# A change to a kernel

A Trainium2 kernel in Tile. Each change is traced through the code before it is run; then its result is given, and at the end why.

## The inputs

From the reference program:

~~~python
D_MODEL = 1024
BATCH = 1
SEQ = 512
DEPTH = 1
MEM_LEN = 256
EPS = 1e-6
MLA_HEADS = 8
MLA_NOPE = 64
MLA_ROPE = 32
MLA_V = 64
MLA_Q_RANK = 384
MLA_KV_RANK = 256
ROPE_THETA = 10000.0
Q_BLOCK = 128
ML_HEADS = 8
ML_DK = 64
ML_DV = 64
ML_CHUNK = 64
CONV_WIDTH = 5
MEM_HEADS = 4
MEM_HEAD_DIM = 128
MLA_WIDTH = MLA_HEADS * MLA_V
ML_WIDTH = ML_HEADS * ML_DV
MEM_WIDTH = MEM_HEADS * MEM_HEAD_DIM
N_BRANCH = 3
BRANCH_WIDTH = 512
N_ML_GATES = 4 * ML_HEADS
N_IN = N_BRANCH * D_MODEL + MLA_Q_RANK + MLA_KV_RANK + MLA_ROPE + 3 * ML_WIDTH + N_ML_GATES + MEM_WIDTH
D_FF = -(-8 * D_MODEL // (3 * 256)) * 256
kernel_name = "hybrid_mla_mlstm_memory_gated_block"
~~~

The reference program's inputs, by name, type and shape:

~~~text
x: float32 [1, 512, 1024]
mem: float32 [1, 256, 1024]
positions: int32 [1, 512]
g_mix: float32 [1, 1024]
w_in: float32 [1, 1024, 5824]
mla_g_q: float32 [1, 384]
mla_g_kv: float32 [1, 256]
mla_w_uq: float32 [1, 384, 8, 96]
mla_w_uk: float32 [1, 256, 8, 64]
mla_w_uv: float32 [1, 256, 8, 64]
ml_conv_w: float32 [1, 5, 512]
ml_w_q: float32 [1, 8, 64, 64]
ml_w_k: float32 [1, 8, 64, 64]
ml_gate_bias: float32 [1, 4, 8]
ml_g_head: float32 [1, 512]
mem_g: float32 [1, 1024]
mem_w_kv: float32 [1, 1024, 1024]
w_branch: float32 [1, 3, 512, 1024]
w_out: float32 [1, 1024, 1024]
g_ffn: float32 [1, 1024]
w_ffn_gate: float32 [1, 1024, 2816]
w_ffn_up: float32 [1, 1024, 2816]
w_ffn_down: float32 [1, 2816, 1024]
g_final: float32 [1024]
~~~

## The kernel

This version passes the check below.

~~~python
from contextlib import ExitStack
from itertools import chain
import numpy as np
import concourse.bass as bass
import concourse.tile as tile
from concourse import mybir
from concourse.masks import make_identity
from concourse._compat import with_exitstack
F32 = mybir.dt.float32
F32R = mybir.dt.float32r
I32 = mybir.dt.int32
AF = mybir.ActivationFunctionType
ALU = mybir.AluOpType
AX = mybir.AxisListType
PSUM = bass.MemoryType.PSUM
P = 128
S = 512
NT = S // P
D = 1024
KD = D // P
DFF = 2816
NF = DFF // P
MEM = 256
NMT = MEM // P
QR = 384
KVR = 256
EPS = 1e-6
MLA_SCALE = 96 ** -0.5
MEM_SCALE = 128 ** -0.5
NEG = -1.0e30
MAGIC = 12582912.0
TWO_PI = 2.0 * np.pi
def _parts(value, bits, count):
    out = []
    rest = np.longdouble(value)
    for _ in range(count):
        m, e = np.frexp(float(rest))
        q = np.floor(m * 2.0 ** bits) / 2.0 ** bits * 2.0 ** int(e)
        out.append(float(q))
        rest = rest - np.longdouble(q)
    return out
_LPI = np.longdouble("6.283185307179586476925286766559005768")
BIG_PARTS = _parts(_LPI * 4096, 7, 7)
PI_PARTS = _parts(_LPI, 12, 3)
@with_exitstack
def block_kernel(ctx, tc, x, mem, pos, inv, g_mix, mem_g, g_ffn, g_final, g_q, g_kv, gate_bias,
                 g_head, conv_w, w_zt, w_kt, w_vm, w_uq, w_uk, w_uv, w_qk,
                 w_br, w_out, w_fg, w_fu, w_fd, out):
    nc = tc.nc
    mm = nc.tensor.matmul
    V = nc.vector
    A = nc.scalar
    const = ctx.enter_context(tc.tile_pool(name="const", bufs=1))
    stage = ctx.enter_context(tc.tile_pool(name="stage", bufs=1))
    ident = const.tile([P, P], F32, name="ident")
    make_identity(nc, ident)
    mhalf = const.tile([P, 32], F32, name="mhalf")
    nc.gpsimd.memset(mhalf, -0.5)
    ones = const.tile([P, P], F32, name="ones")
    nc.gpsimd.memset(ones, 1.0)
    def bcast_rows(t, src):
        nc.gpsimd.dma_start(out=t, in_=src.partition_broadcast(P))
    def split(hi, lo, src, scale=None):
        if scale is None:
            A.activation(hi, src, AF.Copy)
            V.tensor_tensor(out=lo, in0=src, in1=hi, op=ALU.subtract)
        else:
            A.activation(hi, src, AF.Copy, scale=scale)
            V.scalar_tensor_tensor(out=lo, in0=src, scalar=scale, in1=hi, op0=ALU.mult, op1=ALU.subtract)
    def wload(src, n=1024, raw=None, into=None):
        if raw is None:
            raw = stage.tile([P, 1024], F32, name="raw", tag="raw", bufs=2)[:, :n]
            nc.sync.dma_start(out=raw, in_=src)
        hi, lo = into or [stage.tile([P, 1024], F32R, name=nm, tag=nm, bufs=3)[:, :n] for nm in ("w_hi", "w_lo")]
        split(hi, lo, raw)
        return hi, lo
    def mm3(ps, terms, start=True, stop=True):
        n = len(terms)
        for i, (wh, wl, ah, al) in enumerate(terms):
            mm(ps, wh, ah, start=start and i == 0, stop=False)
            mm(ps, wh, al, start=False, stop=False)
            mm(ps, wl, ah, start=False, stop=stop and i == n - 1)
    def bank(pool):
        return pool.tile([P, 512], F32, name=pool.name, tag=pool.name)
    def rsqrt_mean(pool, ss, n, count, tag):
        v = pool.tile([P, n], F32, name=f"{tag}_v", tag=f"{tag}_v", bufs=2)
        V.tensor_scalar(out=v, in0=ss, scalar1=1.0 / count, scalar2=EPS, op0=ALU.mult, op1=ALU.add)
        r = pool.tile([P, n], F32, name=f"{tag}_r", tag=f"{tag}_r", bufs=2)
        nc.gpsimd.tensor_tensor(out=r, in0=v, in1=mhalf[:, :n], op=ALU.pow)
        return r
    def transpose_split(pp, src, nk, hi, lo, t):
        for k0 in range(0, nk, 4):
            n = min(4, nk - k0)
            tp = pp.tile([P, 512], F32, name=pp.name, tag=pp.name)
            for k in range(n):
                nc.tensor.transpose(tp[:, k * P:(k + 1) * P], src[:, (k0 + k) * P:(k0 + k + 1) * P], ident)
            tv = tp[:, :n * P].rearrange("p (k c) -> p k c", k=n)
            split(hi[:, k0:k0 + n, t * P:(t + 1) * P], lo[:, k0:k0 + n, t * P:(t + 1) * P], tv)
    with ExitStack() as mix:
        base = tc.alloc_tile_pool(name="base", bufs=1, side="right")
        pg = tc.alloc_tile_pool(name="pg", bufs=2, space=PSUM)
        psc = tc.alloc_tile_pool(name="psc", bufs=2, space=PSUM)
        ptp = tc.alloc_tile_pool(name="ptp", bufs=2, space=PSUM)
        ppv = tc.alloc_tile_pool(name="ppv", bufs=2, space=PSUM)
        h_hi = base.tile([P, KD, S], F32R, name="h_hi")
        h_lo = base.tile([P, KD, S], F32R, name="h_lo")
        kraw = base.tile([64, S], F32, name="kraw")
        cs = base.tile([P, NT, 64], F32, name="cs")
        ccol = base.tile([P, NT, 2, 32], F32, name="ccol")
        em = base.tile([P, NT, 2, 32], F32, name="em")
        convw = base.tile([P, 4, 5], F32, name="convw")
        gh2 = base.tile([P, 4], F32, name="gh2")
        bias_t = base.tile([P, 1], F32, name="bias_t")
        gq_t = base.tile([P, 3], F32, name="gq_t")
        gkv_t = base.tile([P, 2], F32, name="gkv_t")
        dpool = ctx.enter_context(tc.tile_pool(name="dpool", bufs=1, space=bass.MemoryType.DRAM))
        a_dr = dpool.tile([8, NT, 640], F32, name="a_dr")
        def gemm_t(ps, wh, wl, nk, ah, al, w0=0):
            mm3(ps, [(wh[:, w0 + k * P:w0 + (k + 1) * P], wl[:, w0 + k * P:w0 + (k + 1) * P],
                      ah[:, k], al[:, k]) for k in range(nk)])
        Z_MISC, Z_ML, Z_CKV, Z_CQ, Z_GATE = 4, 5, 17, 19, 22
        def z_tile(idx):
            wh, wl = wload(w_zt[idx])
            ps = bank(pg)
            gemm_t(ps, wh, wl, KD, h_hi, h_lo)
            return ps
        def alloc_o(pool, name):
            return (pool.tile([P, 4, S], F32R, name=f"{name}_hi", tag="o_hi"),
                    pool.tile([P, 4, S], F32R, name=f"{name}_lo", tag="o_lo"))
        def gate(order, m, th):
            A.activation(th, z_tile(Z_GATE + order * 8 + m), AF.Tanh, scale=0.5)
            return th
        def gates(order, held):
            tiles = [o1.tile([P, 4, S], F32, name=f"th_{tag}", tag=tag) for tag in ("o_hi", "o_lo")]
            for m in range(KD):
                held[m] = gate(order, m, tiles[m // 4][:, m % 4])
                yield
        def merge_branch(order, b, o_hi, o_lo, ths):
            def gate_step(m):
                if m < KD and m not in ths:
                    ths[m] = gate(order, m, gpool.tile([P, S], F32, name="th", tag="th", bufs=3))
                    yield
            yield from gate_step(0)
            for m in range(KD):
                yield from gate_step(m + 1)
                if m % 2 == 0:
                    wb = wload(w_br[b, m // 2])
                th = ths.pop(m)
                pj = bank(pg)
                gemm_t(pj, wb[0], wb[1], 4, o_hi, o_lo, w0=(m % 2) * 512)
                if order == 0:
                    V.scalar_tensor_tensor(out=merged[:, m], in0=th, scalar=1.0, in1=pj, op0=ALU.add, op1=ALU.mult)
                else:
                    V.scalar_tensor_tensor(out=th, in0=th, scalar=1.0, in1=pj, op0=ALU.add, op1=ALU.mult)
                    nc.gpsimd.tensor_tensor(out=merged[:, m], in0=merged[:, m], in1=th, op=ALU.add)
                if order == 2:
                    split(mg_hi[:, m], mg_lo[:, m], merged[:, m], scale=0.5)
                yield
        o0 = tc.alloc_tile_pool(name="o0", bufs=1, side="right")
        mp = tc.alloc_tile_pool(name="memp", bufs=1, side="right")
        k_hi = mp.tile([P, 4, MEM], F32R, name="k_hi")
        k_lo = mp.tile([P, 4, MEM], F32R, name="k_lo")
        v_hi = mp.tile([P, NMT, 512], F32R, name="v_hi")
        v_lo = mp.tile([P, NMT, 512], F32R, name="v_lo")
        lf = tc.alloc_tile_pool(name="mlf", bufs=1)
        vhs, kls = [], []
        for i in range(2):
            vh = lf.tile([P, NT, 2, 66], F32R, name=f"vh{i}")
            vhs.append(vh)
            kls.append([lf.tile([P, S], F32R, name=f"klo{i}{u}") for u in range(2)])
        up = lf.tile([P, S + 4], F32, name="up")
        def prepare():
            for dst, src in ((bias_t, gate_bias), (convw, conv_w), (gh2, g_head), (gq_t, g_q), (gkv_t, g_kv)):
                nc.sync.dma_start(out=dst, in_=src)
            V.tensor_scalar(out=gh2, in0=gh2, scalar1=0.5, scalar2=None, op0=ALU.mult)
            nc.gpsimd.memset(up, 0.0)
            for i in range(2):
                nc.gpsimd.memset(vhs[i].rearrange("p t h c -> p (t h) c")[:, :, 64:66].bitcast(F32), 1.0)
                nc.gpsimd.memset(kls[i][0][64:128].bitcast(F32), 0.0)
                nc.gpsimd.memset(kls[i][1][0:64].bitcast(F32), 0.0)
        fronts = {}
        def front(pr):
            klo, vh = kls[pr % 2], vhs[pr % 2]
            ps = z_tile(Z_ML + 3 * pr)
            A.activation(up[:, 2:2 + S], ps, AF.Copy)
            acc = lf.tile([P, S], F32, name="acc", tag="acc", bufs=1)
            V.tensor_scalar(out=acc, in0=up[:, 0:S], scalar1=convw[:, pr, 0:1], scalar2=None, op0=ALU.mult)
            for j in range(1, 5):
                V.scalar_tensor_tensor(out=acc, in0=up[:, j:j + S], scalar=convw[:, pr, j:j + 1], in1=acc,
                                       op0=ALU.mult, op1=ALU.add)
            yield
            ps = z_tile(Z_ML + 3 * pr + 1)
            vt = lf.tile([P, S], F32, name="vt", tag="vt", bufs=1)
            A.activation(vt, ps, AF.Copy)
            tp = bank(ptp)
            for t in range(NT):
                nc.tensor.transpose(tp[:, t * P:(t + 1) * P], vt[:, t * P:(t + 1) * P], ident)
            vl = lf.tile([P, NT, 2, 64], F32R, name="vl", tag="vl", bufs=2)
            split(vh[:, :, :, 0:64], vl, tp.rearrange("p (t h c) -> p t h c", t=NT, h=2))
            th = lf.tile([P, S], F32, name="cth", tag="cth", bufs=1)
            A.activation(th, acc, AF.Tanh, scale=0.5)
            V.scalar_tensor_tensor(out=acc, in0=th, scalar=1.0, in1=acc, op0=ALU.add, op1=ALU.mult)
            c_hi = lf.tile([P, S], F32R, name="c_hi", tag="c_hi", bufs=1)
            c_lo = lf.tile([P, S], F32R, name="c_lo", tag="c_lo", bufs=1)
            split(c_hi, c_lo, acc, scale=0.5)
            wh, wl = wload(w_qk[pr], n=256)
            psq = bank(psc)
            mm3(psq, [(wh[:, 0:P], wl[:, 0:P], c_hi, c_lo)])
            psk = bank(psc)
            mm3(psk, [(wh[:, P:2 * P], wl[:, P:2 * P], c_hi, c_lo)])
            qs_, kh_ = [], []
            for u in range(2):
                own = slice(u * 64, (u + 1) * 64)
                oth = slice((1 - u) * 64, (2 - u) * 64)
                q2 = lf.tile([P, S], F32R, name="q2", tag=f"q2{u}", bufs=2)
                k2 = lf.tile([P, S], F32R, name="k2", tag=f"k2{u}", bufs=2)
                A.activation(q2[own], psq[own], AF.Copy)
                V.tensor_tensor(out=q2[oth], in0=psq[own], in1=q2[own], op=ALU.subtract)
                A.activation(k2[own], psk[own], AF.Copy, scale=0.125)
                A.activation(k2[oth], psk[own], AF.Copy, scale=0.125)
                V.scalar_tensor_tensor(out=klo[u][own], in0=psk[own], scalar=0.125, in1=k2[own],
                                       op0=ALU.mult, op1=ALU.subtract)
                qs_.append(q2)
                kh_.append(k2)
            yield
            ps = z_tile(Z_ML + 3 * pr + 2)
            tho = lf.tile([P, S], F32, name="tho", tag="tho", bufs=2)
            A.activation(tho, ps, AF.Tanh, scale=0.5)
            fronts[pr] = (qs_, kh_, klo, vh, vl, tho)
            yield
        with tc.tile_pool(name="xp", bufs=1) as xp:
            mt_hi = xp.tile([P, KD, MEM], F32R, name="mt_hi")
            mt_lo = xp.tile([P, KD, MEM], F32R, name="mt_lo")
            gx_t = xp.tile([P, KD], F32, name="gx_t")
            mg_t = xp.tile([P, KD], F32, name="mg_t")
            def load_x(src, t, eng):
                xt = xp.tile([P, D], F32, name="xt", tag="xt", bufs=6)
                eng.dma_start(out=xt, in_=src[t * P:(t + 1) * P, :])
                return xt
            nc.scalar.dma_start(out=mg_t, in_=mem_g)
            nc.scalar.dma_start(out=gx_t, in_=g_mix)
            mxs = [load_x(mem, t, nc.sync) for t in range(NMT)]
            wvs = [wload(w_vm[c]) for c in range(2)]
            raws, xs = {}, []
            for c in range(2, 4):
                raws[c] = xp.tile([P, 1024], F32, name=f"vraw{c}")
                nc.sync.dma_start(out=raws[c], in_=w_vm[c])
                xs.append(load_x(x, c - 2, nc.sync))
            xs += [load_x(x, t, nc.sync) for t in range(2, NT)]
            for k0 in range(0, KD, 2):
                tp = bank(ptp if k0 % 4 else pg)
                for k in range(2):
                    for t in range(NMT):
                        c0 = k * MEM + t * P
                        nc.tensor.transpose(tp[:, c0:c0 + P], mxs[t][:, (k0 + k) * P:(k0 + k + 1) * P], ident)
                for k in range(2):
                    split(mt_hi[:, k0 + k], mt_lo[:, k0 + k], tp[:, k * MEM:(k + 1) * MEM], scale=mg_t[:, k0 + k:k0 + k + 1])
            rm = xp.tile([P, NMT], F32, name="rm")
            for t in range(NMT):
                junk = xp.tile([P, D], F32, name="junk", tag="junk", bufs=1)
                ss = xp.tile([P, 1], F32, name="ss", tag="ss", bufs=2)
                A.activation(junk, mxs[t], AF.Square, accum_out=ss)
                V.tensor_copy(rm[:, t:t + 1], rsqrt_mean(xp, ss, 1, D, "n"))
            for t in range(NT):
                junk = xp.tile([P, D], F32, name="junk", tag="junk", bufs=1)
                ss = xp.tile([P, 1], F32, name="ss", tag="ss", bufs=2)
                A.activation(junk, xs[t], AF.Square, accum_out=ss)
                r = rsqrt_mean(xp, ss, 1, D, "n")
                if t % 2:
                    A.activation(xs[t], xs[t], AF.Copy, scale=r)
                else:
                    V.tensor_scalar(out=xs[t], in0=xs[t], scalar1=r, scalar2=None, op0=ALU.mult)
            vps = [bank(psc) for _ in range(NMT)]
            for c in range(4):
                wh, wl = wvs[c] if c < 2 else wload(w_vm[c], raw=raws[c])
                for t in range(NMT):
                    ts = slice(t * P, (t + 1) * P)
                    mm3(vps[t], [(mt_hi[:, 2 * c + k, ts], mt_lo[:, 2 * c + k, ts],
                                  wh[:, k * 512:(k + 1) * 512], wl[:, k * 512:(k + 1) * 512]) for k in range(2)],
                        start=c == 0, stop=c == 3)
            rbc = xp.tile([P, MEM], F32, name="rbc")
            tp = bank(pg)
            for t in range(NMT):
                rb = xp.tile([P, P], F32, name="rb", tag="rb", bufs=2)
                V.tensor_scalar(out=rb, in0=ones, scalar1=rm[:, t:t + 1], scalar2=None, op0=ALU.mult)
                nc.tensor.transpose(tp[:, t * P:(t + 1) * P], rb, ident)
            A.activation(rbc, tp[:, :MEM], AF.Copy)
            for t in range(NMT):
                split(v_hi[:, t], v_lo[:, t], vps[t], scale=rm[:, t:t + 1])
            for h in range(4):
                for k in (2 * h, 2 * h + 1):
                    tp = bank(ptp)
                    for t in range(NT):
                        nc.tensor.transpose(tp[:, t * P:(t + 1) * P], xs[t][:, k * P:(k + 1) * P], ident)
                    split(h_hi[:, k], h_lo[:, k], tp, scale=gx_t[:, k:k + 1])
                wh, wl = wload(w_kt[h])
                ps = bank(pg)
                gemm_t(ps[:, :MEM], wh, wl, KD, mt_hi, mt_lo)
                kf = xp.tile([P, MEM], F32, name="kf", tag="kf", bufs=2)
                V.tensor_tensor(out=kf, in0=ps[:, :MEM], in1=rbc, op=ALU.mult)
                split(k_hi[:, h], k_lo[:, h], kf)
            prepare()
        def gate_chain():
            fp = mq
            G, F = slice(64, 96), slice(96, 128)
            t1 = fp.tile([P, S], F32, name="t1")
            t2 = fp.tile([P, S], F32, name="t2")
            t3 = fp.tile([P, S], F32, name="t3")
            gi = fp.tile([P, S], F32, name="gi")
            ps = z_tile(Z_MISC)
            A.activation(kraw, ps[0:64], AF.Copy)
            V.tensor_scalar(out=gi[64:128], in0=ps[64:128], scalar1=bias_t[64:128], scalar2=None, op0=ALU.add)
            yield
            V.scalar_tensor_tensor(out=t1[F], in0=gi[F], scalar=-1.0, in1=gi[F], op0=ALU.mult, op1=ALU.max)
            A.activation(t1[F], t1[F], AF.Exp, scale=-1.0)
            V.tensor_scalar(out=t2[F], in0=t1[F], scalar1=1.0, scalar2=None, op0=ALU.add)
            A.activation(t3[F], t2[F], AF.Ln)
            V.scalar_tensor_tensor(out=t2[F], in0=t2[F], scalar=-1.0, in1=t1[F], op0=ALU.add, op1=ALU.subtract)
            V.tensor_tensor(out=t3[F], in0=t3[F], in1=t2[F], op=ALU.subtract)
            lg, zero = t1, t2
            V.scalar_tensor_tensor(out=lg[G], in0=gi[F], scalar=0.0, in1=t3[F], op0=ALU.min, op1=ALU.subtract)
            nc.gpsimd.memset(zero[G], 0.0)
            yield
            for d in range(2):
                rev = slice(None, None, -1 if d else 1)
                mrow = fp.tile([P, S], F32, name="mrow", tag="mrow", bufs=1)
                V.tensor_tensor_scan(out=mrow[G, rev], data0=lg[G, rev], data1=gi[G, rev],
                                     initial=NEG, op0=ALU.add, op1=ALU.max)
                crow = fp.tile([P, S], F32, name="crow", tag="crow", bufs=1)
                hs = slice(64 + 8 * d, 72 + 8 * d)
                for j in range(NT):
                    js = slice(j * P, (j + 1) * P)
                    r0, r1 = (0, (j + 1) * P) if d else (j * P, S)
                    nf = S - j * P
                    c0, c1 = (nf, 640) if d else (0, nf)
                    brel = fp.tile([P, S], F32, name="brel", tag="brel", bufs=2)
                    bv = brel[:, r0:r1]
                    V.tensor_tensor_scan(out=bv[G, rev], data0=lg[:, r0:r1][G, rev], data1=zero[G, 0:r1 - r0],
                                         initial=0.0, op0=ALU.add, op1=ALU.add)
                    V.tensor_tensor(out=crow[G, js], in0=gi[G, js], in1=brel[G, js], op=ALU.subtract)
                    V.tensor_tensor(out=bv[G], in0=bv[G], in1=mrow[G, r0:r1], op=ALU.subtract)
                    nc.gpsimd.dma_start(out=a_dr[:, j, c0:c1], in_=brel[hs, r0:r1])
                    if j % 2:
                        yield
                for src, dst in ((crow, ccol), (mrow, em)):
                    tp = bank(ptp)
                    for t in range(NT):
                        nc.tensor.transpose(tp[:, t * 32:(t + 1) * 32], src[G, t * P:(t + 1) * P], ident[G, G])
                    tv = tp[:, :NT * 32].rearrange("p (t r) -> p t r", t=NT)
                    if src is crow:
                        A.activation(dst[:, :, d], tv, AF.Copy)
                    else:
                        A.activation(dst[:, :, d], tv, AF.Exp, scale=-1.0)
                yield
        om_hi, om_lo = alloc_o(o0, "om")
        def rope_angles():
            pos_i = mq.tile([P, NT], I32, name="pos_i")
            nc.gpsimd.dma_start(out=pos_i, in_=pos)
            inv_b = mq.tile([P, 16], F32, name="inv_b")
            bcast_rows(inv_b, inv)
            pos_f = mq.tile([P, NT], F32, name="pos_f")
            V.tensor_copy(pos_f, pos_i)
            def small(name):
                return mq.tile([P, NT, 16], F32, name=name)
            ang = small("ang")
            V.tensor_tensor(out=ang, in0=pos_f.unsqueeze(2).to_broadcast([P, NT, 16]),
                            in1=inv_b.unsqueeze(1).to_broadcast([P, NT, 16]), op=ALU.mult)
            def nearest(dst, src, c):
                V.tensor_scalar(out=dst, in0=src, scalar1=c, scalar2=MAGIC, op0=ALU.mult, op1=ALU.add)
                V.tensor_scalar(out=dst, in0=dst, scalar1=-MAGIC, scalar2=None, op0=ALU.add)
            def take(dst, k, c, src):
                V.scalar_tensor_tensor(out=dst, in0=k, scalar=-c, in1=src, op0=ALU.mult, op1=ALU.add)
            kh, kl, r_, t_ = small("kh"), small("kl"), small("r_"), small("t_")
            nearest(kh, ang, float(1.0 / (4096 * TWO_PI)))
            take(r_, kh, BIG_PARTS[0], ang)
            take(r_, kh, BIG_PARTS[1], r_)
            take(r_, kh, BIG_PARTS[2], r_)
            take(t_, kh, BIG_PARTS[3], r_)
            take(t_, kh, BIG_PARTS[4], t_)
            nearest(kl, t_, float(1.0 / TWO_PI))
            take(r_, kl, PI_PARTS[0], r_)
            take(r_, kh, BIG_PARTS[3], r_)
            take(r_, kh, BIG_PARTS[4], r_)
            take(r_, kl, PI_PARTS[1], r_)
            take(r_, kh, BIG_PARTS[5], r_)
            take(r_, kh, BIG_PARTS[6], r_)
            take(r_, kl, PI_PARTS[2], r_)
            nearest(kl, r_, float(1.0 / TWO_PI))
            for c in PI_PARTS:
                take(r_, kl, c, r_)
            V.tensor_scalar(out=r_, in0=r_, scalar1=3.1415925, scalar2=-3.1415925, op0=ALU.min, op1=ALU.max)
            V.scalar_tensor_tensor(out=t_, in0=r_, scalar=-1.0, in1=r_, op0=ALU.mult, op1=ALU.max)
            half_pi = mq.tile([P, 1], F32, name="half_pi")
            nc.gpsimd.memset(half_pi, float(np.pi / 2))
            c2, s2 = cs[:, :, 0:32], cs[:, :, 32:64]
            for u in range(2):
                A.activation(c2[:, :, u * 16:(u + 1) * 16], t_, AF.Sin, bias=half_pi, scale=-1.0)
            A.activation(s2[:, :, 0:16], r_, AF.Sin, scale=-1.0)
            A.activation(s2[:, :, 16:32], r_, AF.Sin)
            yield
        def mem_units():
            pss = {0: z_tile(0)}
            for h in range(4):
                q_hi = mq.tile([P, S], F32R, name="q_hi", tag="q_hi", bufs=2)
                q_lo = mq.tile([P, S], F32R, name="q_lo", tag="q_lo", bufs=2)
                split(q_hi, q_lo, pss[h], scale=MEM_SCALE)
                if h < 3:
                    pss[h + 1] = z_tile(h + 1)
                pt_hi = mq.tile([P, NMT, S], F32R, name="pt_hi", tag="pt_hi", bufs=1)
                pt_lo = mq.tile([P, NMT, S], F32R, name="pt_lo", tag="pt_lo", bufs=1)
                for half in range(2):
                    pn = []
                    for q in range(2):
                        qs = slice((2 * half + q) * P, (2 * half + q + 1) * P)
                        sc = bank(psc)
                        mm3(sc[:, :MEM], [(q_hi[:, qs], q_lo[:, qs], k_hi[:, h], k_lo[:, h])])
                        pn.append(softmax_rows(nc, mq, sc[:, :MEM], MEM, 4))
                    tp = bank(ptp)
                    for mt in range(NMT):
                        for q in range(2):
                            nc.tensor.transpose(tp[:, mt * 256 + q * P:mt * 256 + (q + 1) * P],
                                                pn[q][:, mt * P:(mt + 1) * P], ident)
                    hs = slice(half * 256, (half + 1) * 256)
                    split(pt_hi[:, :, hs], pt_lo[:, :, hs], tp.rearrange("p (m c) -> p m c", m=NMT))
                    if half == 0:
                        yield
                pv = bank(ppv)
                mm3(pv, [(v_hi[:, mt, h * P:(h + 1) * P], v_lo[:, mt, h * P:(h + 1) * P], pt_hi[:, mt], pt_lo[:, mt])
                         for mt in range(NMT)])
                split(om_hi[:, h], om_lo[:, h], pv)
                yield
        def head(pr, u, hn):
            qs_, kh_, klo, vh, vl, _ = fronts[pr]
            h = 2 * pr + u
            pvs = [bank(ppv) for _ in range(2)]
            st = {}
            def make(j):
                e = lp.tile([P, 640], F32, name="e", tag="e", bufs=3)
                nc.sync.dma_start(out=e, in_=a_dr[h, j].partition_broadcast(P))
                sc = bank(psc)
                js = slice(j * P, (j + 1) * P)
                mm(sc, kh_[u][:, js], qs_[u], start=True, stop=False)
                mm(sc, klo[u][:, js], qs_[u], start=False, stop=True)
                nf = S - j * P
                for d, c0, n, t0 in ((0, 0, nf, j * P), (1, nf, (j + 1) * P, 0)):
                    row = d * 8 + h
                    A.activation(e[:, c0:c0 + n], e[:, c0:c0 + n], AF.Exp, bias=ccol[:, j, d, row:row + 1])
                    dg = e[:, 0:P] if d == 0 else e[:, 640 - P:640]
                    sgn = 1 if d == 0 else -1
                    nc.gpsimd.affine_select(out=dg, in_=dg, pattern=[[sgn, P]], compare_op=ALU.is_ge,
                                            fill=0.0, base=0, channel_multiplier=-sgn)
                    V.tensor_tensor(out=e[:, c0:c0 + n], in0=e[:, c0:c0 + n], in1=sc[:, t0:t0 + n], op=ALU.mult)
                s_hi = lp.tile([P, 640], F32R, name="s_hi", tag="s_hi", bufs=2)
                s_lo = lp.tile([P, 640], F32R, name="s_lo", tag="s_lo", bufs=2)
                split(s_hi, s_lo, e)
                st[j] = (s_hi, s_lo, nf)
            def use(j, d, first, last):
                s_hi, s_lo, nf = st[j]
                c0, n, t0 = (0, nf, j * P) if d == 0 else (nf, (j + 1) * P, 0)
                pv = pvs[d]
                mm(pv[0:66, t0:t0 + n], vh[:, j, u], s_hi[:, c0:c0 + n], start=first, stop=False)
                mm(pv[0:64, t0:t0 + n], vl[:, j, u], s_hi[:, c0:c0 + n], start=False, stop=False)
                mm(pv[0:66, t0:t0 + n], vh[:, j, u], s_lo[:, c0:c0 + n], start=False, stop=last)
            make(0)
            make(3)
            use(0, 0, True, False)
            use(3, 1, True, False)
            use(0, 1, False, False)
            use(3, 0, False, False)
            make(1)
            make(2)
            use(1, 0, False, False)
            use(1, 1, False, False)
            use(2, 0, False, True)
            use(2, 1, False, True)
            yield
            hh = []
            for d in range(2):
                nt_ = lp.tile([66, S], F32, name="nt_", tag="nt_", bufs=2)
                A.activation(nt_, pvs[d][0:66], AF.Copy)
                tp = bank(ptp)
                for t in range(NT):
                    nc.tensor.transpose(tp[:, t * 66:(t + 1) * 66], nt_[:, t * P:(t + 1) * P], ident[0:66, 0:66])
                tv = tp[:, :NT * 66].rearrange("p (t c) -> p t c", t=NT)
                dn = lp.tile([P, NT], F32, name="dn", tag="dn", bufs=2)
                V.tensor_copy(dn, tv[:, :, 64])
                V.scalar_tensor_tensor(out=dn, in0=dn, scalar=-1.0, in1=dn, op0=ALU.mult, op1=ALU.max)
                V.tensor_tensor(out=dn, in0=dn, in1=em[:, :, d, d * 8 + h], op=ALU.max)
                V.reciprocal(dn, dn)
                ht = lp.tile([P, NT, 64], F32, name="ht", tag="ht", bufs=2)
                V.tensor_tensor(out=ht, in0=tv[:, :, 0:64], in1=dn.unsqueeze(2).to_broadcast([P, NT, 64]), op=ALU.mult)
                hh.append(ht)
            V.tensor_tensor(out=hn[:, :, u], in0=hh[0], in1=hh[1], op=ALU.add)
            yield
        def finish_pair(pr, hn, o_hi, o_lo):
            tho = fronts[pr][5]
            sq = lp.tile([P, NT * 2, 64], F32, name="sq", tag="sq", bufs=1)
            hv = hn.rearrange("p t u c -> p (t u) c")
            A.activation(sq, hv, AF.Square)
            ss = lp.tile([P, 8], F32, name="ss8", tag="ss8", bufs=2)
            V.tensor_reduce(out=ss, in_=sq, axis=AX.X, op=ALU.add)
            r = rsqrt_mean(lp, ss, 8, 64, "h")
            V.tensor_tensor(out=hv, in0=hv, in1=r.unsqueeze(2).to_broadcast([P, 8, 64]), op=ALU.mult)
            tp = bank(ptp)
            for t in range(NT):
                nc.tensor.transpose(tp[:, t * P:(t + 1) * P], hn[:, t].rearrange("p u c -> p (u c)"), ident)
            V.scalar_tensor_tensor(out=tho, in0=tho, scalar=1.0, in1=tp, op0=ALU.add, op1=ALU.mult)
            split(o_hi[:, pr], o_lo[:, pr], tho, scale=gh2[:, pr:pr + 1])
        def ml_units(o_hi, o_lo):
            for pr in range(4):
                nxt = front(pr + 2) if pr < 2 else iter(())
                hn = lp.tile([P, NT, 2, 64], F32, name="hn", tag="hn", bufs=2)
                for u in range(2):
                    for _ in head(pr, u, hn):
                        yield
                finish_pair(pr, hn, o_hi, o_lo)
                for _ in nxt:
                    yield
        def run(main, fill, ratio, acc=0.0):
            for _ in main:
                acc += ratio
                while acc >= 1.0:
                    acc -= 1.0
                    next(fill, None)
        mq = tc.alloc_tile_pool(name="mema", bufs=1)
        early = chain(gate_chain(), front(0), rope_angles(), front(1))
        run(mem_units(), early, 1.75)
        for _ in early:
            pass
        mq.release()
        mp.release()
        o1 = tc.alloc_tile_pool(name="o1", bufs=1, side="right")
        gpool = tc.alloc_tile_pool(name="gpool", bufs=1, side="right")
        merged = gpool.tile([P, KD, S], F32, name="merged")
        lp = tc.alloc_tile_pool(name="ml", bufs=1)
        ob_hi, ob_lo = alloc_o(o1, "ob")
        held = {}
        fill = chain(merge_branch(0, 2, om_hi, om_lo, {}), merge_branch(1, 1, ob_hi, ob_lo, {}), gates(2, held))
        run(ml_units(ob_hi, ob_lo), fill, 0.5)
        for _ in range(7):
            next(fill, None)
        lp.release()
        lf.release()
        cqkv = tc.alloc_tile_pool(name="cqkv", bufs=1)
        cq_hi = cqkv.tile([P, 3, S], F32R, name="cq_hi")
        cq_lo = cqkv.tile([P, 3, S], F32R, name="cq_lo")
        ck_hi = cqkv.tile([P, 2, S], F32R, name="ck_hi")
        ck_lo = cqkv.tile([P, 2, S], F32R, name="ck_lo")
        kk = [[cqkv.tile([P, S], F32R, name=f"kk{u}{w}") for w in range(2)] for u in range(2)]
        tabs = [cqkv.tile([P, S], F32, name=f"tab{i}") for i in range(2)]
        def latent_units():
          with tc.tile_pool(name="rope", bufs=1) as rp:
            def sums(sq, i, sqs):
                if i:
                    V.tensor_tensor(out=sqs, in0=sqs, in1=sq, op=ALU.add)
            def factor(sqs, count, tag):
                tp = bank(ptp)
                for t in range(NT):
                    mm(tp[:, 2 * t:2 * t + 2], sqs[:, t * P:(t + 1) * P], ones[:, 0:2], start=True, stop=True)
                ss = rp.tile([P, NT], F32, name=f"ss{tag}")
                V.tensor_copy(ss, tp[:, :2 * NT].rearrange("p (t c) -> p t c", c=2)[:, :, 0])
                return rsqrt_mean(rp, ss, NT, count, tag)
            raws, sqs = [], None
            for i in range(2):
                ps = z_tile(Z_CKV + i)
                sq = rp.tile([P, S], F32, name="sq", tag="sq", bufs=2)
                A.activation(sq, ps, AF.Square)
                sqs = sqs or sq
                sums(sq, i, sqs)
                raw = rp.tile([P, S], F32, name=f"craw{i}")
                V.tensor_scalar(out=raw, in0=ps, scalar1=gkv_t[:, i:i + 1], scalar2=None, op0=ALU.mult)
                raws.append(raw)
                yield
            rk = factor(sqs, KVR, "k")
            rbc = bank(ptp)
            for t in range(NT):
                rb = rp.tile([P, P], F32, name="rb", tag="rb", bufs=2)
                V.tensor_scalar(out=rb, in0=ones, scalar1=rk[:, t:t + 1], scalar2=None, op0=ALU.mult)
                nc.tensor.transpose(rbc[:, t * P:(t + 1) * P], rb, ident)
            for i in range(2):
                V.tensor_tensor(out=raws[i], in0=raws[i], in1=rbc, op=ALU.mult)
                split(ck_hi[:, i], ck_lo[:, i], raws[i])
            sqs = None
            for i in range(3):
                ps = z_tile(Z_CQ + i)
                sq = rp.tile([P, S], F32, name="sq", tag="sq", bufs=2)
                A.activation(sq, ps, AF.Square)
                sqs = sqs or sq
                sums(sq, i, sqs)
                split(cq_hi[:, i], cq_lo[:, i], ps, scale=gq_t[:, i:i + 1])
                if i == 0:
                    sel = rp.tile([64, 4, 32], F32, name="sel")
                    V.tensor_tensor(out=sel[:, 0], in0=ident[0:64, 0:32], in1=ident[0:64, 32:64], op=ALU.add)
                    V.tensor_copy(sel[:, 1:4], sel[:, 0:1].to_broadcast([64, 3, 32]))
                    tp = bank(ptp)
                    for t in range(NT):
                        nc.tensor.transpose(tp[0:64, t * P:(t + 1) * P], cs[:, t], ident)
                    V.tensor_tensor(out=kraw, in0=kraw, in1=tp[0:64], op=ALU.mult)
                    kro = bank(psc)
                    mm(kro, sel.rearrange("p a b -> p (a b)"), kraw, start=True, stop=True)
                    for u in range(2):
                        rs = slice((1 - u) * 64, (2 - u) * 64)
                        split(kk[u][0][rs], kk[u][1][rs], kro[rs])
                yield
            rq = factor(sqs, QR, "q")
            for i in range(2):
                tb = rp.tile([P, NT, P], F32, name=f"tb{i}")
                nc.gpsimd.memset(tb, MLA_SCALE)
                o = 64 if i == 0 else 0
                V.tensor_scalar(out=tb[:, :, o:o + 64], in0=cs, scalar1=MLA_SCALE, scalar2=None, op0=ALU.mult)
                tp = bank(ptp)
                for t in range(NT):
                    V.tensor_scalar(out=tb[:, t], in0=tb[:, t], scalar1=rq[:, t:t + 1], scalar2=None, op0=ALU.mult)
                    nc.tensor.transpose(tp[:, t * P:(t + 1) * P], tb[:, t], ident)
                A.activation(tabs[i], tp, AF.Copy)
            yield
        def mla_units(o_hi, o_lo):
            with tc.tile_pool(name="mla", bufs=1) as ap:
                vv = None
                for pr in range(4):
                    wk = wload(w_uk[pr], n=256)
                    kp = bank(psc)
                    gemm_t(kp, wk[0], wk[1], 2, ck_hi, ck_lo)
                    for u in range(2):
                        rs = slice(u * 64, (u + 1) * 64)
                        split(kk[u][0][rs], kk[u][1][rs], kp[rs])
                    if pr % 2 == 0:
                        wv = wload(w_uv[pr // 2], n=512)
                        vv = ap.tile([P, NT, 4, P], F32R, name="vv", tag="vv", bufs=1)
                        for t in range(NT):
                            ts = slice(t * P, (t + 1) * P)
                            ps = bank(psc)
                            mm3(ps[:, :256], [(ck_hi[:, k, ts], ck_lo[:, k, ts], wv[0][:, k * 256:(k + 1) * 256],
                                               wv[1][:, k * 256:(k + 1) * 256]) for k in range(2)])
                            pvw = ps[:, :256].rearrange("p (h c) -> p h c", h=4)
                            split(vv[:, t, :, 0:64], vv[:, t, :, 64:128], pvw)
                    yield
                    for u in range(2):
                        h = 2 * pr + u
                        wq = wload(w_uq[h], n=384)
                        ps = bank(psc)
                        gemm_t(ps, wq[0], wq[1], 3, cq_hi, cq_lo)
                        qa = ap.tile([P, S], F32, name="pn", tag="pn", bufs=3)
                        V.tensor_tensor(out=qa, in0=ps, in1=tabs[u], op=ALU.mult)
                        q_hi = ap.tile([P, S], F32R, name="qh", tag="qh", bufs=2)
                        q_lo = ap.tile([P, S], F32R, name="ql", tag="ql", bufs=2)
                        split(q_hi, q_lo, qa)
                        for half in range(2):
                            pn = []
                            for q in range(2):
                                qs = slice((2 * half + q) * P, (2 * half + q + 1) * P)
                                sc = bank(psc)
                                mm3(sc, [(q_hi[:, qs], q_lo[:, qs], kk[u][0], kk[u][1])])
                                pn.append(softmax_rows(nc, ap, sc, S, 3))
                            pt_hi = ap.tile([P, NT, 256], F32R, name="pth", tag="pth", bufs=2)
                            pt_lo = ap.tile([P, NT, 256], F32R, name="ptl", tag="ptl", bufs=2)
                            for kt in range(0, NT, 2):
                                tp = bank(ptp)
                                for c in range(2):
                                    for q in range(2):
                                        nc.tensor.transpose(tp[:, c * 256 + q * P:c * 256 + (q + 1) * P],
                                                            pn[q][:, (kt + c) * P:(kt + c + 1) * P], ident)
                                split(pt_hi[:, kt:kt + 2], pt_lo[:, kt:kt + 2], tp.rearrange("p (c q) -> p c q", c=2))
                            pv = bank(ppv)
                            for kt in range(NT):
                                vs = vv[:, kt, (pr % 2) * 2 + u]
                                mm(pv[:, :256], vs, pt_hi[:, kt], start=kt == 0, stop=False)
                                mm(pv[:, :256], vs, pt_lo[:, kt], start=False, stop=kt == NT - 1)
                            ov = ap.tile([P, 256], F32, name="ov", tag="ov", bufs=2)
                            rs = slice(u * 64, (u + 1) * 64)
                            hs = slice(half * 256, (half + 1) * 256)
                            A.activation(ov[rs], pv[64:128, :256], AF.Copy)
                            V.tensor_tensor(out=ov[rs], in0=pv[0:64, :256], in1=ov[rs], op=ALU.add)
                            split(o_hi[rs, pr, hs], o_lo[rs, pr, hs], ov[rs])
                            yield
        run(latent_units(), fill, 0.0)
        for _ in range(2):
            next(fill, None)
        oa_hi, oa_lo = alloc_o(o0, "oa")
        run(mla_units(oa_hi, oa_lo), fill, 1.1)
        for _ in fill:
            pass
        cqkv.release()
        for pool in (ppv, ptp, psc):
            pool.release()
        po = tc.alloc_tile_pool(name="po", bufs=4, space=PSUM)
        pt = tc.alloc_tile_pool(name="pt", bufs=2, space=PSUM)
        mpool = mix.enter_context(tc.tile_pool(name="mpool", bufs=1))
        mg_hi = mpool.tile([P, KD, S], F32R, name="mg_hi")
        mg_lo = mpool.tile([P, KD, S], F32R, name="mg_lo")
        wo_t = [[mpool.tile([P, 1024], F32R, name=f"wo{c}{i}") for i in range(2)] for c in range(4)]
        for _ in merge_branch(2, 0, oa_hi, oa_lo, held):
            pass
        for pool in (gpool, o1, o0, base):
            pool.release()
        keep = ctx.enter_context(tc.tile_pool(name="keep", bufs=1, side="right"))
        hp = tc.alloc_tile_pool(name="hp", bufs=1, side="right")
        gff_b = hp.tile([P, D], F32, name="gff_b")
        bcast_rows(gff_b, g_ffn)
        gfin_b = keep.tile([P, D], F32, name="gfin_b")
        bcast_rows(gfin_b, g_final)
        x2 = [keep.tile([P, D], F32, name=f"x2_{t}") for t in range(NT)]
        for t in range(NT):
            nc.gpsimd.dma_start(out=x2[t], in_=x[t * P:(t + 1) * P, :])
        h2_hi = hp.tile([P, KD, S], F32R, name="h2_hi")
        h2_lo = hp.tile([P, KD, S], F32R, name="h2_lo")
        H = D // 2
        def out_mm(ps, c0, n, w, k0, t, ah, al, start, stop):
            ts = slice(t * P, (t + 1) * P)
            mm3(ps[:, :n], [(ah[:, k0 + k, ts], al[:, k0 + k, ts], w[0][:, k * H + c0:k * H + c0 + n],
                             w[1][:, k * H + c0:k * H + c0 + n]) for k in range(2)], start=start, stop=stop)
        def add_part(ps, t, c0, n, ss):
            xs = x2[t][:, c0:c0 + n]
            V.tensor_tensor(out=xs, in0=ps, in1=xs, op=ALU.add)
            junk = keep.tile([P, H], F32, name="junk", tag="junk", bufs=2)[:, :n]
            A.activation(junk, xs, AF.Square, accum_out=ss)
        def rms(ssum, base_v):
            v = keep.tile([P, 1], F32, name="f_v", tag="f_v", bufs=2)
            V.tensor_scalar(out=v, in0=ssum, scalar1=1.0 / D, scalar2=base_v, op0=ALU.mult, op1=ALU.add)
            r = keep.tile([P, 1], F32, name="f_r", tag="f_r", bufs=2)
            nc.gpsimd.tensor_tensor(out=r, in0=v, in1=mhalf[:, :1], op=ALU.pow)
            return r
        def partial(ssum, base_v):
            v = keep.tile([P, 1], F32, name="f_p", tag="f_p", bufs=2 * NT)
            V.tensor_scalar(out=v, in0=ssum, scalar1=1.0 / D, scalar2=base_v, op0=ALU.mult, op1=ALU.add)
            return v
        def projection(banks, w, nch, tail, ah, al, hold, early, done):
            vs = []
            for half in range(2):
                parts = [[(bank(p), 0, H)] for p in banks[half]] + [None] * half
                if half:
                    parts[-1] = [(bank(p), c0, H // 2) for p, c0 in zip(banks[2], (0, H // 2))]
                lead = nch if half == 0 else nch - tail
                for c in range(lead):
                    wc = wload(w[half, c])
                    for t in range(NT):
                        for part in parts[t]:
                            out_mm(*part, wc, 2 * c, t, ah, al, c == 0, c == nch - 1)
                if half == 0:
                    for t in range(NT):
                        ss = keep.tile([P, 1], F32, name="ssx", tag="ssx", bufs=2 * NT)
                        add_part(parts[t][0][0], t, 0, H, ss)
                        vs.append(partial(ss, EPS))
                        early(t)
                else:
                    wcs = hold(lead)
                    for t in range(NT):
                        for part in parts[t]:
                            for i, c in enumerate(range(lead, nch)):
                                out_mm(*part, wcs[i], 2 * c, t, ah, al, c == 0, c == nch - 1)
                            ps, c0, n = part
                            ss = keep.tile([P, 1], F32, name="ssx", tag="ssx", bufs=2 * NT)
                            add_part(ps[:, :n], t, H + c0, n, ss)
                            if c0 + n < H:
                                vs[t] = partial(ss, vs[t])
                        done(t, rms(ss, vs[t]))
        def hold_out(lead):
            return [wload(w_out[1, c], into=wo_t[c]) for c in range(lead, 4)]
        def to_h2(t, r):
            xn = hp.tile([P, D], F32, name="xn", tag="xn", bufs=2)
            for u in range(2):
                us = slice(u * H, (u + 1) * H)
                V.scalar_tensor_tensor(out=xn[:, us], in0=x2[t][:, us], scalar=r, in1=gff_b[:, us], op0=ALU.mult, op1=ALU.mult)
            transpose_split(pt, xn, KD, h2_hi, h2_lo, t)
        projection(((po,) * 4, (po,) * 3, (po, pg)), w_out, 4, 4, mg_hi, mg_lo, hold_out, lambda t: None, to_h2)
    fin = ctx.enter_context(tc.tile_pool(name="fin", bufs=1))
    act_hi = fin.tile([P, NF, S], F32R, name="act_hi")
    act_lo = fin.tile([P, NF, S], F32R, name="act_lo")
    for f in range(NF):
        pss = []
        ws = [wload(w[f]) for w in (w_fg, w_fu)]
        pss = [bank(pg), bank(po)]
        nsp = 2 if f < 2 else 1
        for q in range(nsp):
            cs = slice(q * S // nsp, (q + 1) * S // nsp)
            for ps, (wh, wl) in zip(pss, ws):
                mm3(ps[:, cs], [(wh[:, k * P:(k + 1) * P], wl[:, k * P:(k + 1) * P], h2_hi[:, k, cs], h2_lo[:, k, cs])
                                for k in range(KD)])
        th = fin.tile([P, S], F32, name="th", tag="th", bufs=2)
        A.activation(th, pss[0], AF.Tanh, scale=0.5)
        V.scalar_tensor_tensor(out=th, in0=th, scalar=1.0, in1=pss[0], op0=ALU.add, op1=ALU.mult)
        V.tensor_tensor(out=th, in0=th, in1=pss[1], op=ALU.mult)
        split(act_hi[:, f], act_lo[:, f], th, scale=0.5)
    hp.release()
    last = tc.alloc_tile_pool(name="last", bufs=1, side="right")
    wd_t = [[last.tile([P, 1024], F32R, name=f"wd{c}{i}") for i in range(2)] for c in range(3)]
    xg = [last.tile([P, D], F32, name=f"xg{t}") for t in range(NT)]
    def hold_down(lead):
        return [wload(w_fd[1, c], into=wd_t[c - lead]) for c in range(lead, NF // 2)]
    def gain_low(t):
        nc.gpsimd.tensor_tensor(out=xg[t][:, :H], in0=x2[t][:, :H], in1=gfin_b[:, :H], op=ALU.mult)
    def store(t, r):
        rows = slice(t * P, (t + 1) * P)
        A.activation(xg[t][:, :H], xg[t][:, :H], AF.Copy, scale=r)
        nc.scalar.dma_start(out=out[rows, :H], in_=xg[t][:, :H])
        V.scalar_tensor_tensor(out=xg[t][:, H:], in0=x2[t][:, H:], scalar=r, in1=gfin_b[:, H:], op0=ALU.mult, op1=ALU.mult)
        nc.sync.dma_start(out=out[rows, H:], in_=xg[t][:, H:])
    projection(((po,) * 4, (pg, pg, pt), (pt, po)),
               w_fd, NF // 2, 3, act_hi, act_lo, hold_down, gain_low, store)
    for pool in (last, pt, po, pg):
        pool.release()
def softmax_rows(nc, pool, sc, n, bufs):
    nm = pool.tile([P, 1], F32, name="nm", tag="nm", bufs=4)
    nc.vector.tensor_reduce(out=nm, in_=sc, axis=AX.X, op=ALU.max, negate=True)
    pn = pool.tile([P, n], F32, name="pn", tag="pn", bufs=bufs)
    sm = pool.tile([P, 1], F32, name="sm", tag="sm", bufs=4)
    nc.scalar.activation(pn, sc, AF.Exp, bias=nm, accum_out=sm)
    rs = pool.tile([P, 1], F32, name="rs", tag="rs", bufs=4)
    nc.vector.reciprocal(rs, sm)
    nc.scalar.activation(pn, pn, AF.Copy, scale=rs)
    return pn
def kernel(**inputs):
    import concourse.bacc as bacc
    from concourse.bass_utils import run_bass_kernel_spmd
    g = {k: np.asarray(v) for k, v in inputs.items()}
    f = np.float32
    def tiles(w, n):
        k, c = w.shape
        return w.reshape(k // P, P, c // n, n).transpose(2, 1, 0, 3).reshape(c // n, P, (k // P) * n)
    def rows(w, n):
        k, c = w.shape
        return w.reshape(k // (n * P), n, P, c).transpose(0, 2, 1, 3).reshape(k // (n * P), P, n * c)
    w_in = g["w_in"][0]
    cuts = np.cumsum([0, 3 * D, QR, KVR, 32, 512, 512, 512, 32, 512])
    z_gate, z_cq, z_ckv, z_kr, z_mu, z_mv, z_mo, z_mg, z_mq = (w_in[:, cuts[i]:cuts[i + 1]] for i in range(9))
    mg = z_mg.reshape(D, 2, 2, 8)
    pad = np.zeros((D, 16), f)
    misc = np.concatenate([z_kr, z_kr[:, 16:], z_kr[:, :16], mg[:, :, 0].reshape(D, 16), pad,
                           mg[:, :, 1].reshape(D, 16), pad], 1)
    gb = g["ml_gate_bias"][0].reshape(2, 2, 8)
    bias = np.concatenate([np.zeros(64, f), gb[:, 0].reshape(16), pad[0], gb[:, 1].reshape(16), pad[0]])
    ml = [tiles(w, P) for w in (z_mu, z_mv, z_mo)]
    w_zt = np.concatenate([tiles(z_mq, P), tiles(misc, P), np.stack(ml, 1).reshape(12, P, 1024), tiles(z_ckv, P), tiles(z_cq, P)]
                          + [tiles(z_gate[:, b * D:(b + 1) * D], P) for b in (2, 1, 0)])
    w_kv = g["mem_w_kv"][0]
    uq = g["mla_w_uq"][0]
    nope, rope = uq[:, :, :64], uq[:, :, 64:]
    swap = np.concatenate([rope[:, :, 16:], rope[:, :, :16]], 2)
    w_uq = np.concatenate([tiles(np.concatenate([a[:, h] for a in ((nope, rope, swap) if h % 2 == 0 else (rope, swap, nope))],
                                                1), P) for h in range(8)])
    uk = g["mla_w_uk"][0].reshape(2, P, 4, P)
    uv = g["mla_w_uv"][0].reshape(2, P, 2, 256)
    qk = np.zeros((4, P, 2, P), f)
    for i, nm in enumerate(("ml_w_q", "ml_w_k")):
        w = g[nm][0]
        for h in range(8):
            u = slice((h % 2) * 64, (h % 2) * 64 + 64)
            qk[h // 2, u, i, u] = w[h]
    w_br = np.stack([tiles(g["w_branch"][0, b], P).reshape(4, 2, P, 512).transpose(0, 2, 1, 3).reshape(4, P, 1024)
                     for b in range(3)])
    fd = g["w_ffn_down"][0]
    wo = g["w_out"][0]
    arrays = {
        "x": g["x"][0], "mem": g["mem"][0], "pos": g["positions"][0].reshape(NT, P).T,
        "inv": (f(10000.0) ** (-np.arange(16, dtype=f) / f(16))).astype(f),
        "g_mix": g["g_mix"][0].reshape(KD, P).T, "mem_g": g["mem_g"][0].reshape(KD, P).T, "g_ffn": g["g_ffn"][0], "g_final": g["g_final"],
        "g_q": g["mla_g_q"][0].reshape(3, P).T, "g_kv": g["mla_g_kv"][0].reshape(2, P).T, "gate_bias": bias.reshape(P, 1),
        "g_head": g["ml_g_head"][0].reshape(4, P).T,
        "conv_w": g["ml_conv_w"][0].reshape(5, 4, P).transpose(2, 1, 0),
        "w_zt": w_zt,
        "w_kt": tiles(w_kv[:, :512], P), "w_vm": rows(w_kv[:, 512:], 2),
        "w_uq": w_uq, "w_uk": uk.transpose(2, 1, 0, 3).reshape(4, P, 256), "w_uv": uv.transpose(2, 1, 0, 3).reshape(2, P, 512),
        "w_qk": qk.reshape(4, P, 256), "w_br": w_br,
        "w_out": np.stack([rows(wo[:, :512], 2), rows(wo[:, 512:], 2)]),
        "w_fg": tiles(g["w_ffn_gate"][0], P), "w_fu": tiles(g["w_ffn_up"][0], P),
        "w_fd": np.stack([rows(fd[:, :512], 2), rows(fd[:, 512:], 2)]),
    }
    arrays = {k: np.ascontiguousarray(v) for k, v in arrays.items()}
    nc = bacc.Bacc("TRN2", target_bir_lowering=False, num_devices=1)
    args = [nc.dram_tensor(f"{k}_d", a.shape, mybir.dt.from_np(a.dtype), kind="ExternalInput").ap() for k, a in arrays.items()]
    y = nc.dram_tensor("y_d", (S, D), F32, kind="ExternalOutput").ap()
    with tile.TileContext(nc, schedule_with_timeline_sim=True) as tc:
        block_kernel(tc, *args, y)
    r = run_bass_kernel_spmd(nc, [{f"{k}_d": a for k, a in arrays.items()}], core_ids=[0])
    return r.results[0]["y_d"].reshape(1, S, D)
~~~

## The check

Each version is built for the chip and then run in the instruction-level simulator with its race detector on. The run must end, and the outputs must be finite and agree with the reference within bounds. A version can fail by a data race, a semaphore race, a deadlock, NaN or inf, wrong values, a read of memory that it has not written, or a refusal by the build. The simulator fills memory that was never written with NaN and refuses most reads of bytes that still belong to an earlier tile. Tile gives a tile its slot at its first write; tiles of one tag take their slots in the order in which the code first writes them, while other ready work may be reordered; a deadlock over slots is found when the kernel is built.

## Change 1, to the kernel above

~~~diff
--- before.py
+++ after.py
@@ -119,9 +119,9 @@
             mm3(ps, [(wh[:, w0 + k * P:w0 + (k + 1) * P], wl[:, w0 + k * P:w0 + (k + 1) * P],
                       ah[:, k], al[:, k]) for k in range(nk)])
         Z_MISC, Z_ML, Z_CKV, Z_CQ, Z_GATE = 4, 5, 17, 19, 22
-        def z_tile(idx):
+        def z_tile(idx, pool=pg):
             wh, wl = wload(w_zt[idx])
-            ps = bank(pg)
+            ps = bank(pool)
             gemm_t(ps, wh, wl, KD, h_hi, h_lo)
             return ps
         def alloc_o(pool, name):
@@ -181,7 +181,7 @@
         fronts = {}
         def front(pr):
             klo, vh = kls[pr % 2], vhs[pr % 2]
-            ps = z_tile(Z_ML + 3 * pr)
+            ps = z_tile(Z_ML + 3 * pr, pg if pr == 0 else pg)
             A.activation(up[:, 2:2 + S], ps, AF.Copy)
             acc = lf.tile([P, S], F32, name="acc", tag="acc", bufs=1)
             V.tensor_scalar(out=acc, in0=up[:, 0:S], scalar1=convw[:, pr, 0:1], scalar2=None, op0=ALU.mult)
@@ -307,7 +307,7 @@
             t2 = fp.tile([P, S], F32, name="t2")
             t3 = fp.tile([P, S], F32, name="t3")
             gi = fp.tile([P, S], F32, name="gi")
-            ps = z_tile(Z_MISC)
+            ps = z_tile(Z_MISC, ppv)
             A.activation(kraw, ps[0:64], AF.Copy)
             V.tensor_scalar(out=gi[64:128], in0=ps[64:128], scalar1=bias_t[64:128], scalar2=None, op0=ALU.add)
             yield
@@ -541,6 +541,11 @@
             next(fill, None)
         lp.release()
         lf.release()
+        for pool in (ppv, ptp, psc):
+            pool.release()
+        psc = tc.alloc_tile_pool(name="psc", bufs=3, space=PSUM)
+        ptp = tc.alloc_tile_pool(name="ptp", bufs=2, space=PSUM)
+        ppv = tc.alloc_tile_pool(name="ppv", bufs=1, space=PSUM)
         cqkv = tc.alloc_tile_pool(name="cqkv", bufs=1)
         cq_hi = cqkv.tile([P, 3, S], F32R, name="cq_hi")
         cq_lo = cqkv.tile([P, 3, S], F32R, name="cq_lo")
@@ -619,7 +624,7 @@
                 vv = None
                 for pr in range(4):
                     wk = wload(w_uk[pr], n=256)
-                    kp = bank(psc)
+                    kp = bank(pg)
                     gemm_t(kp, wk[0], wk[1], 2, ck_hi, ck_lo)
                     for u in range(2):
                         rs = slice(u * 64, (u + 1) * 64)
@@ -638,7 +643,7 @@
                     for u in range(2):
                         h = 2 * pr + u
                         wq = wload(w_uq[h], n=384)
-                        ps = bank(psc)
+                        ps = bank(pg)
                         gemm_t(ps, wq[0], wq[1], 3, cq_hi, cq_lo)
                         qa = ap.tile([P, S], F32, name="pn", tag="pn", bufs=3)
                         V.tensor_tensor(out=qa, in0=ps, in1=tabs[u], op=ALU.mult)
~~~

### Trace

1. The hunks in order.
 - `z_tile(idx, pool=pg)` now takes its bank from a named PSUM pool.
 - `front` passes `pg if pr == 0 else pg`, which is `pg` for every `pr`.
 - `gate_chain` passes `ppv` for the `Z_MISC` tile.
 - After `lf.release()`, `ppv`, `ptp` and `psc` are released and allocated again with 3, 2 and 1 buffers for `psc`, `ptp` and `ppv`.
 - In `mla_units`, `kp` moves from `psc` to `pg`.
 - In `mla_units`, the query projection `ps` moves from `psc` to `pg`.

2. The default argument. `pool=pg` is evaluated when `z_tile` is defined. `pg = tc.alloc_tile_pool(name="pg", bufs=2, space=PSUM)` stands earlier in the same `with`, and `pg` is not rebound before its release at the end. The calls without a second argument (`z_tile(Z_GATE + order * 8 + m)`, `z_tile(0)`, `z_tile(Z_CKV + i)`) still use `pg`. The loop name `pool` in `block_kernel` is distinct from the parameter. The `front` hunk therefore changes nothing.

3. `Z_MISC` in `ppv`. `ppv` has two buffers at this point. Can the tile be stuck behind `pv` of `mem_units`, or the reverse?
 - `run` draws from `early` only at yields of `mem_units`. The first yield of head 0 is after `half == 0`, before any `pv = bank(ppv)`. With ratio 1.75 the first draw makes one `next`, which runs `gate_chain` to its first yield.
 - In that stretch `gemm_t` writes the whole [128, 512] bank, the first matmul with `start=True`. Then `A.activation(kraw, ps[0:64], ...)` and `V.tensor_scalar(out=gi[64:128], in0=ps[64:128], ...)` read it, and nothing reads it after.
 - Head 0's `pv` comes next and takes the other slot, or this one once those two reads end. Later heads hold one `pv` each, consumed by `split(om_hi[:, h], om_lo[:, h], pv)` before the yield.
 - No more than two are live. ScalarE and VectorE may read PSUM; the partition slices start at 0 and 64 as before.

4. The `ppv` pairs in `head`. `pvs = [bank(ppv) for _ in range(2)]` fills both slots across yields. Does anything between those yields ask for `ppv`? `early` is drained by `for _ in early: pass` before `ml_units` starts, so `gate_chain` is over. `fill` uses `bank(pg)` and `z_tile` with its default, and `nxt = front(pr + 2)` uses `pg`, `ptp` and `psc`. None asks for `ppv`, so this closes.

5. The release point. Allocation order in PSUM was `pg`, `psc`, `ptp`, `ppv`; the release goes `ppv`, `ptp`, `psc`, last in first out, with `pg` beneath still open. Two questions follow: is any old tile still to be used, and do closures see the new pools?
 - `run(ml_units(...))` has ended, so every `front`, `head` and `finish_pair` has been traced to its end. `fronts` holds `qs_, kh_, klo, vh, vl, tho`, all SBUF.
 - The suspended `fill` is somewhere in the merges or gates. `merge_branch` consumes `pj` before each yield and `gate` consumes its bank in one expression, both in `pg`. No old `psc`, `ptp` or `ppv` tile has a later accessor.
 - The functions read `psc`, `ptp` and `ppv` as enclosing variables at call time, so `latent_units` and `mla_units`, whose bodies run later, get the new objects. No generator started earlier mentions the three again.
 - SBUF pools (`gpool`, `o1`, `o0`, `base`) are open here, as they are at the later PSUM release in the starting code; this is the same kind of release, in another memory.

6. Banks. Each `bank` is [128, 512] fp32 = 2048 bytes per partition, one bank. New total: `pg` 2 + `psc` 3 + `ptp` 2 + `ppv` 1 = 8, and the Trainium skill gives PSUM eight 2 KiB banks per partition. Afterwards the unchanged `for pool in (ppv, ptp, psc)` releases the new pools in reverse order of allocation, freeing 6 for `po` (4) and `pt` (2). The total is 8 again.

7. Leftover accumulate bits. Banks now pass from old `psc`/`ptp`/`ppv` tiles to differently named ones. Can an accumulation pick up stale sums? The Trainium skill says in its PSUM page that a first matmul with the start flag clears the bits over its bank and quadrants and overwrites.
 - First writes in the new pools are: the `factor` matmuls (`start=True, stop=True` each), transposes, `mm(kro, ..., start=True, stop=True)`, `mm3` with default `start=True`, and `mm(pv[:, :256], vs, pt_hi[:, kt], start=kt == 0, ...)`.
 - `factor` issues four one-shot groups in a bank; a later start clears bits but not data, and none accumulates. Every accumulating tile holds one group at a time, so nothing stale is added.

8. Unwritten bytes. `kro` gets M = 4*32 = 128 partitions and 512 columns before `split(..., kro[rs])`. `tp[0:64]` is filled by four 64-row transposes. `sc` is full width for `softmax_rows(nc, ap, sc, S, 3)`. `ps[:, :256]` and `pv[:, :256]` are read only in the written columns. No read reaches beyond what is written.

9. `ppv` with one buffer in `mla_units`. Does any trip need two? Trip `pr=0, u=0, half=0`: eight matmuls into `pv`, then the copy of `pv[64:128, :256]` and the add of `pv[0:64, :256]`; nothing later reads it. `half=1` takes the slot after these two. `pr=2, u=1` and the last `pr=3, u=1, half=1` are the same. `latent_units` takes no `ppv`. The wait always points at earlier code, so this costs time only.

10. `psc` with three buffers: `kro`, the four `ps[:, :256]` tiles and `sc` are each consumed before long; at most the two `sc` of a half overlap. `ptp` is still two: in `latent_units`, `rbc` is read out by `V.tensor_tensor(out=raws[i], ..., in1=rbc, ...)` before the next `bank(ptp)`.

11. `kp` and `ps` in `pg`, shared with `fill`. Could the two streams each hold a `pg` slot and wait for the other?
 - Trip 0: `kp` written by 2*3 matmuls, read by `split(kk[u][0][rs], ...)` for u = 0, 1, dead before the yield. Then `fill` draws: either `gate` (bank written, Tanh read) or `pj` (12 matmuls, one VectorE read), dead at its yield.
 - `wq`'s `ps` gets 9 matmuls, then the multiply by `tabs[u]` reads it, before any yield.
 - So at every yield, no `pg` tile has a reader still to be traced. Each new `pg` tile waits only on readers earlier in code.
 - Could stage weights close a cycle? `wb` is held from even `m` to odd `m`, while `wk`, `wv`, `wq` and a gate's weights are loaded between. `w_hi` has three slots and each other pair is consumed soon after its load. The live count in code order is `wb`, plus `wk` or `wv` or `wq`, or a gate's: two.
 - Slots of a tag go in code order, so the earliest unfinished instruction never waits on a later one. The cycle does not exist.

12. Operands of the moved tiles. `kp` feeds `split` with partition slices 0:64 and 64:128, and `ps` is one PSUM input of a `tensor_tensor` with `tabs[u]` in SBUF, as the skill's single PSUM input rule wants. Matmuls span 512 fp32 columns, one bank. GpSimd touches none of them. Tile supplies the orderings between TensorE, ScalarE and VectorE on each bank.

13. Weighing. No SBUF size changes and no arithmetic changes; only bank placement does. The riskiest new access is the first write into the reallocated pools over banks that `head` and `finish_pair` used; it closes because `run(ml_units(ob_hi, ob_lo), fill, 0.5)` has traced every old reader before the release, and `fill` lives in `pg` alone. What remains is how the builder takes a second pool of the same name, which the printed lines do not show to be refused. The forecast is that the version runs to the end with the right values.

Verdict before the run: it passes the check (chance of passing: 93 in 100).

### Result

The version passed the check.

## Why change 1 passed

A near version deadlocked:

~~~text
DeadlockException: Deadlock detected!
Tile ppv_1425 (needed by I-1459, InstMatmult from kernel.py::461) is waiting for a slot of tag 'ppv' (without tag= or offset=, a tile's tag is its name) of pool 'ppv' (bufs=1); all of that tag's slots are held by ppv_1424.
Tile s_hi_1479 (needed by I-1481, InstActivation from kernel.py::65) is waiting for a slot of tag 's_hi' (without tag= or offset=, a tile's tag is its name) of pool 'ml' (bufs=2); all of that tag's slots are held by s_hi_1437, s_hi_1452.
[cut]
~~~

From that version to this one (the hunks that bear on the fault; 5 others are left out):

~~~diff
--- before.py
+++ after.py
@@ -100,7 +100,7 @@
         base = tc.alloc_tile_pool(name="base", bufs=1, side="right")
         pg = tc.alloc_tile_pool(name="pg", bufs=2, space=PSUM)
-        psc = tc.alloc_tile_pool(name="psc", bufs=3, space=PSUM)
+        psc = tc.alloc_tile_pool(name="psc", bufs=2, space=PSUM)
         ptp = tc.alloc_tile_pool(name="ptp", bufs=2, space=PSUM)
-        ppv = tc.alloc_tile_pool(name="ppv", bufs=1, space=PSUM)
+        ppv = tc.alloc_tile_pool(name="ppv", bufs=2, space=PSUM)
         h_hi = base.tile([P, KD, S], F32R, name="h_hi")
         h_lo = base.tile([P, KD, S], F32R, name="h_lo")
@@ -542,4 +542,9 @@
         lp.release()
         lf.release()
+        for pool in (ppv, ptp, psc):
+            pool.release()
+        psc = tc.alloc_tile_pool(name="psc", bufs=3, space=PSUM)
+        ptp = tc.alloc_tile_pool(name="ptp", bufs=2, space=PSUM)
+        ppv = tc.alloc_tile_pool(name="ppv", bufs=1, space=PSUM)
         cqkv = tc.alloc_tile_pool(name="cqkv", bufs=1)
         cq_hi = cqkv.tile([P, 3, S], F32R, name="cq_hi")
~~~

The easiest place to break is `head`. It takes `pvs = [bank(ppv) for _ in range(2)]` and keeps both until the `A.activation(nt_, pvs[d][0:66], AF.Copy)` reads, so `ppv` needs two slots there. The unchanged `ppv` allocation with `bufs=2` supplies them. The change puts `bufs=1` only after `run(ml_units(ob_hi, ob_lo), fill, 0.5)` and the release of the old pools; in `mla_units` one `pv` is read out before the next is written.

The near version had `ppv` at one slot and `psc` at three from the start. There `use(0, 0, True, False)` likely gives the slot to ppv_1424, and `use(3, 1, True, False)` waits with ppv_1425. Both `s_hi` slots (s_hi_1437 and s_hi_1452, likely from `make(0)` and `make(3)`) still have readers among the blocked matmuls, so `make(1)` waits with s_hi_1479. The last `pvs[0]` matmul, `use(2, 0, False, True)`, needs `make(2)`, so ppv_1424 never frees.

The deciding rule: a slot is taken at first write, as the check's text says, and is held until its tile's last access, here a read. The bank total is eight in both versions, within the eight that the Trainium skill's PSUM page gives.

On a chip. No chip run of this version is shown, and a pass in the simulator leaves that open.

The trace in hindsight. Steps 4 and 9 decided it: two `ppv` slots while `head` runs, and one enough once only `mla_units` uses the pool. Step 5 supports them, since every old-pool reader is traced before the release. Step 10's "at most the two `sc` of a half overlap" is false as a limit: with `bufs=3` nothing printed stops a third `sc` being written before the first two are read, and this is harmless. Step 13 left open whether the builder accepts a second pool of the same name; the pass shows that it does here. The bank sums 2 + 3 + 2 + 1 = 8 and 2 + 4 + 2 = 8 hold, as do 6, 9 and 12 matmuls for `kp`, `ps` and `pj`.

To carry over. When a PSUM pool's buffer count changes for one phase of a kernel, count the tiles each phase keeps open between first write and last read, and check that the smaller count starts only after the last code that holds more.
